# A change to a kernel

A Trainium2 kernel in Tile. Each change is traced through the code before it is run; then its result is given, and at the end why.

## The inputs

From the reference program:

~~~python
D_MODEL = 1024
BATCH = 1
SEQ = 1024
DEPTH = 1
N_Q_HEADS = 8
HEAD_DIM = 64
N_KV_GROUPS = 2
ATTN_WIDTH = N_Q_HEADS * HEAD_DIM
CMP_BLOCK = 32
CMP_STRIDE = 16
CMP_HIDDEN = 256
SEL_BLOCK = 64
SEL_TOPN = 16
WINDOW = 512
Q_BLOCK = 128
LRU_WIDTH = D_MODEL - ATTN_WIDTH
LRU_BLOCKS = 8
LRU_BLOCK_DIM = LRU_WIDTH // LRU_BLOCKS
CONV_WIDTH = 4
LRU_C = 8.0
IN_WIDTH = ATTN_WIDTH + 6 * N_KV_GROUPS * HEAD_DIM + 3 * N_Q_HEADS + 2 * LRU_WIDTH
D_FF = 2816
NORM_EPS = 1e-6
kernel_name = 'hymba_nsa_rglru_macaron_sandwich'
_drawn_inputs = setup_inputs
def setup_inputs(seed: int = 0) -> dict:
    key = jax.random.key(seed)
    keys = iter(jax.random.split(key, 40))
    def nrm(shape, scale):
        return jax.random.normal(next(keys), shape, jnp.float32) * scale
    def gain(n):
        return 1.0 + nrm((DEPTH, n), 0.02)
    D, L = D_MODEL, DEPTH
    u = jax.random.uniform(next(keys), (L, LRU_WIDTH), jnp.float32, minval=0.9, maxval=0.999)
    sig = u ** (1.0 / LRU_C)
    lru_lambda = jnp.log(sig) - jnp.log1p(-sig)
    return {
        'x': nrm((BATCH, SEQ, D), 1.0),
        'ffn1_pre_g': gain(D), 'ffn1_post_g': gain(D),
        'ffn1_w_gate': nrm((L, D, D_FF), D ** -0.5), 'ffn1_w_up': nrm((L, D, D_FF), D ** -0.5),
        'ffn1_w_down': nrm((L, D_FF, D), D_FF ** -0.5),
        'mix_pre_g': gain(D), 'mix_post_g': gain(D),
        'w_in': nrm((L, D, IN_WIDTH), D ** -0.5),
        'cmp_k_pe': nrm((L, CMP_BLOCK, HEAD_DIM), 0.1),
        'cmp_k_w1': nrm((L, CMP_BLOCK * HEAD_DIM, CMP_HIDDEN), (CMP_BLOCK * HEAD_DIM) ** -0.5),
        'cmp_k_w2': nrm((L, CMP_HIDDEN, HEAD_DIM), CMP_HIDDEN ** -0.5),
        'cmp_v_pe': nrm((L, CMP_BLOCK, HEAD_DIM), 0.1),
        'cmp_v_w1': nrm((L, CMP_BLOCK * HEAD_DIM, CMP_HIDDEN), (CMP_BLOCK * HEAD_DIM) ** -0.5),
        'cmp_v_w2': nrm((L, CMP_HIDDEN, HEAD_DIM), CMP_HIDDEN ** -0.5),
        'conv_w': nrm((L, CONV_WIDTH, LRU_WIDTH), CONV_WIDTH ** -0.5),
        'conv_b': nrm((L, LRU_WIDTH), 0.01),
        'lru_w_a': nrm((L, LRU_BLOCKS, LRU_BLOCK_DIM, LRU_BLOCK_DIM), LRU_BLOCK_DIM ** -0.5),
        'lru_b_a': nrm((L, LRU_WIDTH), 0.01),
        'lru_w_x': nrm((L, LRU_BLOCKS, LRU_BLOCK_DIM, LRU_BLOCK_DIM), LRU_BLOCK_DIM ** -0.5),
        'lru_b_x': nrm((L, LRU_WIDTH), 0.01),
        'lru_lambda': lru_lambda,
        'attn_out_g': gain(ATTN_WIDTH), 'lru_out_g': gain(LRU_WIDTH),
        'w_out': nrm((L, D, D), D ** -0.5),
        'ffn2_pre_g': gain(D), 'ffn2_post_g': gain(D),
        'ffn2_w_gate': nrm((L, D, D_FF), D ** -0.5), 'ffn2_w_up': nrm((L, D, D_FF), D ** -0.5),
        'ffn2_w_down': nrm((L, D_FF, D), D_FF ** -0.5),
    }
def setup_inputs(seed=0):
    import zlib
    import numpy as np
    out = dict(_drawn_inputs(seed))
    spreads = {}
    factors = {'ffn1_pre_g': 3.48,
     'ffn1_post_g': 5.428,
     'mix_pre_g': 3.009,
     'mix_post_g': 13.101,
     'cmp_k_pe': 8.0,
     'lru_b_a': 54.135,
     'lru_b_x': 41.422,
     'attn_out_g': 23.895,
     'lru_out_g': 25.622,
     'ffn2_pre_g': 19.656,
     'ffn2_post_g': 36.445,
     'cmp_v_pe': 5.31,
     'conv_b': 4.517}
    for name, (base, spread) in spreads.items():
        noise = np.random.default_rng([zlib.crc32(name.encode()), seed]).standard_normal(out[name].shape)
        drawn = base * np.exp(spread * noise) if base else spread * noise
        out[name] = __import__('jax').numpy.asarray(drawn.astype(out[name].dtype))
    for name, factor in factors.items():
        out[name] = (out[name] * factor).astype(out[name].dtype)
    return out
~~~

## The kernel

This version passes the check below.

~~~python
from contextlib import ExitStack
import concourse.bass as bass
import concourse.tile as tile
from concourse import mybir
from concourse._compat import with_exitstack
from concourse.masks import make_identity
F32 = mybir.dt.float32
F32R = mybir.dt.float32r
BF16 = mybir.dt.bfloat16
AF = mybir.ActivationFunctionType
OP = mybir.AluOpType
PSUM = bass.MemoryType.PSUM
DRAM = bass.MemoryType.DRAM
D = 1024
T = 1024
HT = 512
DFF = 2816
NH = 8
DH = 64
NC = 63
LRU = 512
EPS = 1e-6
NEG = -1.0e32
CAP = 1.0e28
NP = 11
WR, WH, WS = 4, 6, 3
EARLY = 2
PJ, SC, PT_, SB, PTB = 2, 3, 2, 4, 4
SKEW = 2
LAG = 2
GELU_C = 0.7978845608028654
COL = dict(q=0, kc=512, vc=640, ks=768, vs=896, kw=1024, vw=1152, gl=1280, xr=1304, xg=1816)
@with_exitstack
def layer(ctx: ExitStack, tc: tile.TileContext, I: dict, out: bass.AP):
    nc = tc.nc
    def pool(stack, name, **kw):
        kw.setdefault("reuse_waits", "tile")
        return stack.enter_context(tc.tile_pool(name=name, bufs=1, **kw))
    const = pool(ctx, "const")
    small = pool(ctx, "small")
    wp = pool(ctx, "wp")
    dram = pool(ctx, "dram", space=DRAM, reuse_waits="pool")
    tt = nc.vector.tensor_tensor
    idt = const.tile([128, 128], F32, name="idt")
    make_identity(nc, idt)
    mhalf = const.tile([128, 1], F32, name="mhalf")
    nc.vector.memset(mhalf, -0.5)
    ones = const.tile([128, 1], F32, name="ones")
    nc.vector.memset(ones, 1.0)
    banks = {}
    def psum(stack, name, *groups):
        banks.clear()
        for i, tags in enumerate(groups):
            pl = pool(stack, f"{name}{i}", space=PSUM)
            banks.update({tag: (pl, n) for tag, n in tags.items()})
    def ptile(tag):
        pl, n = banks[tag]
        return pl.tile([128, 512], F32, name=tag, bufs=n)
    def either(cycle=[]):
        names = [t for t in ("pa", "pb") if t in banks] or ["sc", "pt"]
        cycle.append(0)
        return ptile(names[len(cycle) % 2])
    plan = [("ffn1_pre_g", 8), ("mix_pre_g", 8), ("ffn2_pre_g", 8), ("attn_out_g", 4), ("lru_out_g", 4),
            ("conv_b", 4), ("lru_b_a", 4), ("lru_b_x", 4), ("lru_lambda", 4), ("conv_w", 16)]
    PCOL = {}
    par = const.tile([128, 64], F32, name="par")
    def load_params():
        rows = const.tile([64, 128], F32, name="rows")
        at = 0
        for name, n in plan:
            src = I[name][0]
            src = src.rearrange("w (k p) -> (w k) p", p=128) if name == "conv_w" else src.rearrange("(k p) -> k p", p=128)
            nc.gpsimd.dma_start(rows[at:at + n, :], src)
            PCOL[name] = at
            at += n
        pp = either()
        nc.tensor.transpose(pp[:, :64], rows, idt[:64, :64])
        nc.vector.tensor_copy(par, pp[:, :64])
    def pcol(name, k):
        return par[:, PCOL[name] + k:PCOL[name] + k + 1]
    def bcast_row(dst, vec, scale):
        nc.gpsimd.dma_start(dst, bass.AP(tensor=vec.tensor, offset=vec.offset, ap=[[0, 128], [1, D]]))
        if scale != 1.0:
            nc.vector.tensor_scalar(dst, dst, scale, None, op0=OP.mult)
    def stat(name, shape=(128, 1), bufs=8):
        return small.tile(list(shape), F32, name=name, bufs=bufs)
    def rsqrt_mean(ss, n):
        v = stat("v")
        nc.vector.tensor_scalar(v, ss, 1.0 / n, EPS, op0=OP.mult, op1=OP.add)
        r = stat("r")
        nc.gpsimd.tensor_tensor(r, v, mhalf, op=OP.pow)
        return r
    def rms_scale(src, pl):
        junk = pl.tile([128, D], BF16, name="junk")
        ss = stat("ss")
        nc.scalar.activation(junk, src, AF.Square, accum_out=ss)
        return rsqrt_mean(ss, D)
    def split(hi, lo, src, sc=None):
        if sc is None:
            nc.scalar.activation(hi, src, AF.Copy)
            tt(lo, src, hi.bitcast(F32), op=OP.subtract)
        else:
            nc.scalar.activation(hi, src, AF.Copy, scale=sc)
            nc.vector.scalar_tensor_tensor(lo, src, sc, hi.bitcast(F32), op0=OP.mult, op1=OP.subtract)
    def halves(src, n=512, eng=None):
        w = wp.tile([128, 2, 512], F32R, name="wh", bufs=WH)
        if eng is None:
            split(w[:, 0, :n], w[:, 1, :n], src)
        else:
            eng.tensor_copy(w[:, 0, :n], src)
            tt(w[:, 1, :n], src, w[:, 0, :n].bitcast(F32), op=OP.subtract)
        return w
    def raw():
        return wp.tile([128, 2, 512], F32, name="wr", bufs=WR)
    def mm3(p, a, b, start, stop):
        nc.tensor.matmul(p, a[0], b[0], start=start, stop=False)
        nc.tensor.matmul(p, a[0], b[1], start=False, stop=False)
        nc.tensor.matmul(p, a[1], b[0], start=False, stop=stop)
    def cols(w, k, n=128):
        return w[:, 0, k * n:(k + 1) * n], w[:, 1, k * n:(k + 1) * n]
    def transposed(rows, dt, tag=None):
        p = ptile(tag) if tag else either()
        for t in range(4):
            nc.tensor.transpose(p[:, t * 128:(t + 1) * 128], rows[t][:, dt * 128:(dt + 1) * 128], idt)
        return p
    def then(*gens):
        for g in gens:
            yield from g
    def residual(pl, h, f, g, src, dst, norm):
        for t in range(4):
            rs = slice(h * HT + t * 128, h * HT + (t + 1) * 128)
            x = pl.tile([128, D], F32, name="xres")
            nc.sync.dma_start(x, src[rs])
            r = rms_scale(f[t], pl)
            nc.vector.scalar_tensor_tensor(f[t], f[t], r, g, op0=OP.mult, op1=OP.mult)
            yield
            tt(f[t], f[t], x, op=OP.add)
            nc.sync.dma_start(dst[rs], f[t])
            if norm:
                r = rms_scale(f[t], pl)
                nc.vector.tensor_scalar(f[t], f[t], r, None, op0=OP.mult)
            yield
    def run(gen):
        for _ in gen:
            pass
    def merge(*gens):
        live = [[g, n, 0] for g, n in gens]
        while live:
            it = min(live, key=lambda v: (v[2] + 0.5) / v[1])
            it[2] += 1
            if it[2] > it[1] + 1 or next(it[0], live) is live:
                live.remove(it)
    def rows_of(pl, name):
        return [pl.tile([128, D], F32, name=f"{name}{t}") for t in range(4)]
    hid = dram.tile([2, NP, 2, 128, HT], F32, name="hid")
    spill = dram.tile([EARLY, 2, 2, 128, HT], F32, name="spill")
    turn = [0]
    class Ffn:
        def __init__(self, name, gname, wg, wu, wd, gpost, src, dst, norm):
            self.name, self.g = name, gname
            self.Wgu = [I[w][0].rearrange("(k p) f -> p k f", p=128) for w in (wg, wu)]
            self.Wd = I[wd][0].rearrange("(k p) d -> p k d", p=128)
            self.gpost, self.src, self.dst, self.norm = I[gpost][0], src, dst, norm
            self.XH, self.A, self.pair = {}, {}, {}
            self.sws, self.shid, self.sxc = ExitStack(), ExitStack(), ExitStack()
            self.ws = pool(self.sws, "ws" + name)
            self.xa, self.xf, self.xd, self.ap, self.at = (
                pool(self.shid, n + name) for n in ("xa", "xf", "xd", "ap", "at"))
        def hat(self, pl, i, k, a, b=None, op=None, eng=None):
            if b is not None:
                s = self.xf.tile([128, HT], F32, name="xs", bufs=2)
                eng.tensor_tensor(s, a, b, op=op)
                a = s
            x = self.XH[i, k] = pl.tile([128, 2, HT], F32R, name=f"xh{i}_{k}", tag=f"xh{i}_{k}")
            split(x[:, 0], x[:, 1], a)
        def part(self, rows, dt, h):
            p = transposed(rows, dt)
            if dt < 4:
                x = self.xf.tile([128, HT], F32, name=f"x{h}_{dt}")
            else:
                if h == 0:
                    self.pair[dt] = self.xd.tile([128, 2, HT], F32, name="xp", tag=f"xh6_{dt - 4}")
                x = self.pair[dt][:, h]
            nc.scalar.activation(x, p, AF.Copy, scale=pcol(self.g, dt))
            return x
        def build0(self, rows):
            A = self.A
            for k in range(4):
                for dt in (k, k + 4):
                    A[dt] = self.part(rows, dt, 0)
                self.hat(self.xa, 5, k, A[k], A[k + 4], OP.add, nc.vector)
                self.hat(self.xa, 3, k, A[k])
        def build1(self, rows, close):
            A, B = self.A, {}
            xb = pool(self.shid, "xb" + self.name)
            for k in range(4):
                B[k + 4] = self.part(rows, k + 4, 1)
                self.hat(xb, 1, k, A[k], B[k + 4], OP.add, nc.vector)
                yield
            for k in range(4):
                self.hat(xb, 7, k, A[k + 4], B[k + 4], OP.subtract, nc.gpsimd)
                B[k] = self.part(rows, k, 1)
                yield
            close()
            xc = pool(self.sxc, "xc" + self.name, side="right")
            for k in range(4):
                self.hat(xc, 4, k, B[k + 4])
                yield
            for k in range(4):
                self.hat(xc, 2, k, B[k], B[k + 4], OP.add, nc.vector)
                yield
            for k in range(4):
                self.hat(self.xd, 6, k, B[k], A[k], OP.subtract, nc.gpsimd)
                yield
        def wsum(self, a, b, op, every):
            s = self.ws.tile([128, 512], F32, name="ws", bufs=WS)
            turn[0] += 1
            (nc.vector if turn[0] % every == 0 else nc.gpsimd).tensor_tensor(s, a, b, op=op)
            return s
        def load(self, m, f, js=(0, 1)):
            r = {}
            for j in js:
                r[j] = raw()
                nc.sync.dma_start(r[j].rearrange("p a (k n) -> p (a k) n", k=4),
                                  self.Wgu[m][:, :, (f + j * NP) * 128:(f + j * NP + 1) * 128])
            return r
        def prod(self, i, a, b=None, op=None):
            w = halves(self.wsum(a, b, op, 5) if op else a)
            q = either()
            for k in range(4):
                mm3(q, cols(w, k), (self.XH[i, k][:, 0], self.XH[i, k][:, 1]), k == 0, k == 3)
            return q
        def keep(self, name):
            return self.ap.tile([128, HT], F32, name=name, bufs=2)
        def first(self, r):
            b12, b22 = r[1][:, 0], r[1][:, 1]
            a, b, d = self.keep("ca"), self.keep("cb"), self.keep("cd")
            nc.scalar.activation(a, self.prod(5, b22), AF.Copy)
            q = self.prod(3, b12, b22, OP.subtract)
            nc.scalar.activation(b, q, AF.Copy)
            tt(d, q, a, op=OP.add)
            return a, b, d
        def rest(self, r, a, b):
            b11, b21, b12, b22 = r[0][:, 0], r[0][:, 1], r[1][:, 0], r[1][:, 1]
            g = self.keep("cg")
            q = self.prod(1, b11, b22, OP.add)
            tt(g, q, a, op=OP.subtract)
            tt(b, q, b, op=OP.add)
            tt(g, self.prod(7, b21, b22, OP.add), g, op=OP.add)
            q = self.prod(4, b21, b11, OP.subtract)
            tt(g, q, g, op=OP.add)
            nc.scalar.activation(a, q, AF.Copy)
            yield 0, 0, g
            q = self.prod(2, b11)
            tt(a, q, a, op=OP.add)
            tt(b, b, q, op=OP.subtract)
            yield 1, 0, a
            tt(b, self.prod(6, b11, b12, OP.add), b, op=OP.add)
            yield 1, 1, b
        def silu(self, S, h, j, c):
            S[h, j] = self.at.tile([128, HT], F32, name=f"S{h}{j}")
            nc.scalar.activation(S[h, j], c, AF.Silu)
        def product(self, S, f, h, j, c):
            tt(S[h, j], S[h, j], c, op=OP.mult)
            nc.sync.dma_start(hid[h, f, j], S[h, j])
        def early(self):
            for f in range(EARLY):
                S = {}
                for m in range(2):
                    a, b, d = self.first(self.load(m, f, (1,)))
                    nc.sync.dma_start(spill[f, m, 0], a)
                    nc.sync.dma_start(spill[f, m, 1], b)
                    if m == 0:
                        self.silu(S, 0, 1, d)
                    else:
                        self.product(S, f, 0, 1, d)
                    yield
        def hidden(self):
            for f in range(NP):
                S = {}
                for m in range(2):
                    r = self.load(m, f)
                    if f < EARLY:
                        a, b = self.keep("ca"), self.keep("cb")
                        nc.sync.dma_start(a, spill[f, m, 0])
                        nc.sync.dma_start(b, spill[f, m, 1])
                        outs = []
                    else:
                        a, b, d = self.first(r)
                        outs = [(0, 1, d)]
                    for v in then(outs, self.rest(r, a, b)):
                        if m == 0:
                            self.silu(S, *v)
                        else:
                            self.product(S, f, *v)
        def down(self, under=None, beside=None):
            self.shid.close()
            self.sxc.close()
            sp, s1, s0, sh = (ExitStack() for _ in range(4))
            if under:
                under()
            rp = pool(sp, "rp" + self.name, side="right")
            f1 = {1: rows_of(pool(s1, "f1" + self.name, side="right"), "f1_")}
            f1[0] = rows_of(pool(s0, "f0" + self.name, side="right"), "f0_")
            hp = [pool(sh, "ha" + self.name), pool(sh, "hb" + self.name)]
            g = rp.tile([128, D], F32, name="gpost")
            bcast_row(g, self.gpost, 0.5)
            def res(h):
                return residual(rp, h, f1[h], g, self.src, self.dst, self.norm)
            self.products(hp, f1, lambda: run(res(0)), beside(f1[0]) if beside else ())
            sh.close()
            self.sws.close()
            return f1, res(1), sp, s1, s0
        def products(self, hp, f1, done, beside):
            Wd, T_ = self.Wd, {}
            def load(i, j, f):
                T_[i, j, f] = x = hp[(i, j) == (2, 2) or f > 7].tile([128, HT], F32, name=f"h{max(i, j)}{i * j}_{f}")
                nc.sync.dma_start(x, hid[i - 1, f, j - 1])
            XA = {1: ((1, 1), (2, 2), OP.add), 2: ((2, 1), (2, 2), OP.add), 3: ((1, 1),), 4: ((2, 2),),
                  5: ((1, 1), (1, 2), OP.add), 6: ((2, 1), (1, 1), OP.subtract), 7: ((1, 2), (2, 2), OP.subtract)}
            WB = {1: ((1, 1), (2, 2), OP.add), 2: ((1, 1),), 3: ((1, 2), (2, 2), OP.subtract),
                  4: ((2, 1), (1, 1), OP.subtract), 5: ((2, 2),), 6: ((1, 1), (1, 2), OP.add),
                  7: ((2, 1), (2, 2), OP.add)}
            AHEAD = {3: (2, 2), 4: (2, 1)}
            def prod(i, tag, side=()):
                X = [ptile(tag) for _ in range(4)]
                side = iter(side)
                for f in range(NP):
                    if i == 5:
                        load(1, 1, f)
                        load(1, 2, f)
                    v = XA[i]
                    t = [T_[*ij, f] for ij in v[:2]] if len(v) == 3 else T_[*v[0], f]
                    x = halves(self.wsum(*t, v[2], 4) if len(v) == 3 else t)
                    v, r = WB[i], raw()
                    if i in (6, 7):
                        nc.sync.dma_start(r, Wd[:, f + (i == 7) * NP].rearrange("p (j n) -> p j n", j=2))
                    else:
                        for n, (k, j) in enumerate(v[:2]):
                            nc.sync.dma_start(r[:, n], Wd[:, f + (k - 1) * NP, (j - 1) * 512:j * 512])
                    w = halves(self.wsum(r[:, 0], r[:, 1], v[2], 4) if len(v) == 3 else r[:, 0])
                    if i in AHEAD:
                        load(*AHEAD[i], f)
                    for t in range(4):
                        mm3(X[t], cols(x, t), (w[:, 0], w[:, 1]), f == 0, f == NP - 1)
                    next(side, None)
                for _ in side:
                    pass
                return X
            def L(h, t):
                return f1[h][t][:, 0:512]
            def R(h, t):
                return f1[h][t][:, 512:1024]
            for t, X in enumerate(prod(5, "pa")):
                nc.scalar.activation(L(0, t), X, AF.Copy)
            for t, X in enumerate(prod(3, "pb")):
                nc.scalar.activation(R(1, t), X, AF.Copy)
                tt(R(0, t), X, L(0, t), op=OP.add)
            for t, X in enumerate(prod(1, "pa")):
                tt(L(0, t), X, L(0, t), op=OP.subtract)
                tt(R(1, t), X, R(1, t), op=OP.add)
            for t, X in enumerate(prod(7, "pb")):
                tt(L(0, t), X, L(0, t), op=OP.add)
            for t, X in enumerate(prod(4, "pa")):
                tt(L(0, t), X, L(0, t), op=OP.add)
                nc.scalar.activation(L(1, t), X, AF.Copy)
            done()
            for t, X in enumerate(prod(2, "pb")):
                tt(L(1, t), X, L(1, t), op=OP.add)
                tt(R(1, t), R(1, t), X, op=OP.subtract)
            for t, X in enumerate(prod(6, "pa", beside)):
                tt(R(1, t), X, R(1, t), op=OP.add)
    X = I["x"][0]
    h1 = dram.tile([T, D], F32, name="h1")
    h2 = dram.tile([T, D], F32, name="h2")
    dq = [[dram.tile([128, 2, HT], F32, name=f"dq{h}{c}") for c in range(4)] for h in range(2)]
    dy = [[dram.tile([8, 128, 256], F32, name=f"dy{h}{pr}") for pr in range(2)] for h in range(2)]
    dl = [dram.tile([512, HT], F32, name=f"dl{h}") for h in range(2)]
    K2 = {which: dram.tile([128, T], F32, name="d" + which) for which in ("kc", "vc")}
    fps, sr1, sr0 = (ExitStack() for _ in range(3))
    psum(fps, "psf", dict(pa=4), dict(pb=4))
    F1 = Ffn("1", "ffn1_pre_g", "ffn1_w_gate", "ffn1_w_up", "ffn1_w_down", "ffn1_post_g", X, h1, True)
    r1p = pool(sr1, "r1", side="right")
    r0p = pool(sr0, "r0", side="right")
    def load_norm(pl, h):
        rows = rows_of(pl, "x")
        for t in range(4):
            nc.sync.dma_start(rows[t], X[h * HT + t * 128:h * HT + (t + 1) * 128])
        for t in range(4):
            r = rms_scale(rows[t], r1p)
            nc.vector.tensor_scalar(rows[t], rows[t], r, None, op0=OP.mult)
        return rows
    rows0 = load_norm(r0p, 0)
    load_params()
    F1.build0(rows0)
    rows1 = load_norm(r1p, 1)
    sr0.close()
    merge((F1.build1(rows1, sr1.close), 20), (F1.early(), 2 * EARLY))
    F1.hidden()
    def to_T(pl, rows, res, tag):
        for dt in range(8):
            p = transposed(rows, dt, tag)
            x = pl.tile([128, 2, HT], F32R, name=f"xT{dt}")
            split(x[:, 0], x[:, 1], p, pcol("mix_pre_g", dt))
            res.append(x)
            yield
    sxta, eps_ = ExitStack(), ExitStack()
    xT = [[], []]
    f1, res1, srp, sf1, sf0 = F1.down(lambda: xT.append(pool(sxta, "xta", side="right")),
                                      lambda rows: to_T(xT[2], rows, xT[0], "pb"))
    sf0.close()
    fps.close()
    psum(eps_, "pse", dict(sc=SC, av=1), dict(pj=PJ, pt=PT_))
    skv, sxtb, sep, slk, slp, scp = (ExitStack() for _ in range(6))
    kv = pool(skv, "kv")
    KA = kv.tile([128, 2, 2, T], F32R, name="KA")
    V = kv.tile([128, 8, 2, 2, 128], F32R, name="V")
    KC = kv.tile([128, 2, 64], F32R, name="KC")
    VC = kv.tile([64, 2, 128], F32R, name="VC")
    gates = kv.tile([128, 8, 24], F32, name="gates")
    DS = kv.tile([128, 1024], F32, name="DS")
    DW = kv.tile([128, 640], F32, name="DW")
    DC = kv.tile([128, 128], F32, name="DC")
    qsc = kv.tile([128, 4], F32, name="qsc")
    def tables():
        nc.vector.memset(KC.bitcast(F32)[:, :, 63:64], 0.0)
        nc.vector.memset(VC.bitcast(F32), 0.0)
        for h in range(NH):
            nc.vector.memset(qsc[(h % 2) * 64:(h % 2) * 64 + 64, h // 2:h // 2 + 1], 2.0 ** (h - 2))
        for tl, n, step, base in ((DS, 1024, 1, -896), (DW, 640, 1, -512), (DC, 128, 16, -865)):
            nc.gpsimd.iota(tl, pattern=[[step, n]], base=base, channel_multiplier=-1,
                           allow_small_or_imprecise_dtypes=True)
            nc.gpsimd.affine_select(tl, tl, pattern=[[-step, n]], compare_op=OP.is_ge, fill=NEG, base=-base,
                                    channel_multiplier=1)
        nc.gpsimd.affine_select(DW, DW, pattern=[[1, 640]], compare_op=OP.is_ge, fill=NEG, base=511 - 512,
                                channel_multiplier=-1)
    Win = I["w_in"][0].rearrange("(k p) f -> p k f", p=128)
    def pipeline(tasks):
        def prep(c):
            if c is None:
                return None
            c0, n = c
            r = raw()
            if n < 128:
                nc.sync.dma_start(r[:, 0, :8 * n].rearrange("p (k n) -> p k n", k=8), Win[:, :, c0:c0 + n])
                return halves(r[:, 0, :8 * n], 8 * n, nc.gpsimd)
            nc.sync.dma_start(r.rearrange("p a (k n) -> p (a k) n", k=4), Win[:, :, c0:c0 + n])
            return [halves(r[:, a], 512, nc.gpsimd) for a in range(2)]
        nxt = prep(tasks[0][0])
        for i, (_, steps) in enumerate(tasks):
            w = nxt
            if i + 1 < len(tasks):
                nxt = prep(tasks[i + 1][0])
            yield from steps(w)
    def at(name, c=0, n=128):
        return COL[name] + c * 128, n
    def chain(p, w, h):
        for dt in range(8):
            mm3(p, cols(w[dt // 4], dt % 4), (xT[h][dt][:, 0], xT[h][dt][:, 1]), dt == 0, dt == 7)
            yield
    def in_cmp(h, which):
        def steps(w):
            p = ptile("pj")
            yield from chain(p, w, h)
            c = ep.tile([128, HT], F32, name="cv")
            nc.scalar.activation(c, p, AF.Copy)
            nc.sync.dma_start(K2[which][:, h * HT:(h + 1) * HT], c)
        return at(which), steps
    def in_key(h, br):
        def steps(w):
            p = ptile("pj")
            yield from chain(p, w, h)
            tl = ep.tile([128, 2, HT], F32R, name="tl", bufs=2)
            split(tl[:, 0], tl[:, 1], p)
            for g in range(2):
                for j in range(2):
                    nc.sync.dma_start(KA.bitcast(F32)[j * 64:(j + 1) * 64, g, br, h * HT:(h + 1) * HT],
                                      tl.bitcast(F32)[g * 64:(g + 1) * 64, j, :])
        return at(("ks", "kw")[br]), steps
    def in_query(h, c):
        def steps(w):
            p = ptile("pj")
            yield from chain(p, w, h)
            tl = ep.tile([128, 2, HT], F32R, name="tl", bufs=2)
            split(tl[:, 0], tl[:, 1], p, qsc[:, c:c + 1])
            nc.sync.dma_start(dq[h][c], tl.bitcast(F32))
        return at("q", c), steps
    def in_val(h, b):
        def steps(w):
            p = ptile("pj")
            yield from chain(p, w, h)
            c = ep.tile([128, HT], F32, name="cv")
            nc.scalar.activation(c, p, AF.Copy)
            yield
            yield
            pt = ptile("pt")
            for t in range(4):
                nc.tensor.transpose(pt[:, t * 128:(t + 1) * 128], c[:, t * 128:(t + 1) * 128], idt)
            pv = pt.rearrange("p (t g d) -> p t g d", t=4, g=2)
            split(V[:, h * 4:h * 4 + 4, b, :, 0:64], V[:, h * 4:h * 4 + 4, b, :, 64:128], pv)
        return at(("vs", "vw")[b]), steps
    def in_gate(h):
        def steps(w):
            p = ptile("pj")
            for dt in range(8):
                mm3(p[:24], cols(w, dt, 24), (xT[h][dt][:, 0], xT[h][dt][:, 1]), dt == 0, dt == 7)
                yield
            c = ep.tile([128, HT], F32, name="cv")
            nc.scalar.activation(c[:24], p[:24], AF.Exp, scale=-1.0)
            yield
            yield
            pt = ptile("pt")
            for t in range(4):
                nc.tensor.transpose(pt[:, t * 24:(t + 1) * 24], c[:24, t * 128:(t + 1) * 128], idt[:24, :24])
            g = gates[:, h * 4:h * 4 + 4].rearrange("p t n -> p (t n)")
            nc.vector.tensor_scalar(g, pt[:, :96], 1.0, None, op0=OP.add)
            nc.vector.reciprocal(g, g)
        return at("gl", 0, 24), steps
    lk = pool(slk, "lk")
    hx = lk.tile([128, 4, 3], F32, name="hx")
    hst = lk.tile([128, 4], F32, name="hst")
    lc = lk.tile([128, 8, 4], F32, name="lc")
    ab, ey, s_, z_, acc_, mx, ncs, cs = (lc[:, i] for i in range(8))
    gw = lk.tile([128, 2, 2, 4, 128], F32R, name="gw")
    ep = pool(sep, "ep")
    def lru_constants(lp):
        nc.vector.memset(hx, 0.0)
        nc.vector.memset(hst, 0.0)
        lam = par[:, PCOL["lru_lambda"]:PCOL["lru_lambda"] + 4]
        nc.scalar.activation(ab, lam, AF.Abs)
        nc.scalar.activation(ey, ab, AF.Exp, scale=-1.0)
        nc.vector.tensor_scalar(s_, ey, 2.0, None, op0=OP.add)
        nc.vector.reciprocal(s_, s_)
        tt(s_, s_, ey, op=OP.mult)
        tt(z_, s_, s_, op=OP.mult)
        nc.vector.tensor_scalar(acc_, z_, 1.0 / 17, 1.0 / 15, op0=OP.mult, op1=OP.add)
        for d in (13, 11, 9, 7, 5, 3, 1):
            tt(acc_, acc_, z_, op=OP.mult)
            nc.vector.tensor_scalar(acc_, acc_, 1.0 / d, None, op0=OP.add)
        tt(acc_, acc_, s_, op=OP.mult)
        nc.vector.tensor_scalar(mx, lam, -1.0, 0.0, op0=OP.mult, op1=OP.max)
        nc.vector.scalar_tensor_tensor(acc_, acc_, 2.0, mx, op0=OP.mult, op1=OP.add)
        nc.vector.tensor_scalar(ncs, acc_, 8.0, None, op0=OP.mult)
        nc.vector.tensor_scalar(cs, acc_, -8.0, None, op0=OP.mult)
        for j, name in enumerate(("lru_w_a", "lru_w_x")):
            graw = lp.tile([128, 4, 128], F32, name="asq")
            nc.vector.memset(graw, 0.0)
            src = I[name][0].rearrange("(c b) d e -> b d c e", b=2)
            for b in range(2):
                nc.sync.dma_start(graw[b * 64:(b + 1) * 64, :, b * 64:(b + 1) * 64], src[b])
            split(gw[:, j, 0], gw[:, j, 1], graw)
    class Lru:
        def __init__(self, lp, h):
            self.lp, self.h = lp, h
            self.r = lk.tile([128, 4, HT], F32, name="lr")
            self.i, self.xc = (lp.tile([128, 4, HT], F32, name=n) for n in ("li", "lxc"))
            self.xs = {}
        def conv(self, c):
            def steps(w):
                p = ptile("pj")
                yield from chain(p, w, self.h)
                xr = self.lp.tile([128, 3 + HT], F32, name="xr")
                nc.vector.tensor_copy(xr[:, 0:3], hx[:, c])
                nc.scalar.activation(xr[:, 3:], p, AF.Copy)
                nc.vector.tensor_copy(hx[:, c], xr[:, HT:HT + 3])
                xc = self.xc[:, c]
                nc.vector.tensor_scalar(xc, xr[:, 3:], pcol("conv_w", 12 + c), pcol("conv_b", c),
                                        op0=OP.mult, op1=OP.add)
                for w in (2, 1, 0):
                    nc.vector.scalar_tensor_tensor(xc, xr[:, w:w + HT], pcol("conv_w", w * 4 + c), xc,
                                                   op0=OP.mult, op1=OP.add)
                xs = self.xs[c] = ep.tile([128, 2, HT], F32R, name="tl", bufs=2)
                split(xs[:, 0], xs[:, 1], xc)
            return at("xr", c), steps
        def gate(self, c):
            def steps(_):
                xs = self.xs[c]
                for j, bn, to in ((0, "lru_b_a", self.r), (1, "lru_b_x", self.i)):
                    p = ptile("pj")
                    mm3(p, (gw[:, j, 0, c], gw[:, j, 1, c]), (xs[:, 0], xs[:, 1]), True, True)
                    nc.scalar.activation(to[:, c], p, AF.Identity, bias=pcol(bn, c))
                    yield
            return None, steps
        def scan(self):
            r, i, xc = self.r, self.i, self.xc
            for g in (r, i):
                nc.scalar.activation(g, g, AF.Sigmoid)
            yield
            for c in range(4):
                nc.gpsimd.tensor_tensor(xc[:, c], xc[:, c], i[:, c], op=OP.mult)
                nc.scalar.activation(i[:, c], r[:, c], AF.Exp, scale=cs[:, c:c + 1])
                nc.scalar.activation(r[:, c], r[:, c], AF.Tanh, scale=ncs[:, c:c + 1])
                yield
                nc.vector.tensor_scalar(r[:, c], r[:, c], 0.0, None, op0=OP.max)
                a2 = self.lp.tile([128, HT], F32, name="asq")
                nc.scalar.activation(a2, i[:, c], AF.Square)
                nc.vector.scalar_tensor_tensor(r[:, c], a2, 1.0, r[:, c], op0=OP.add, op1=OP.mult)
                yield
            nc.scalar.activation(r, r, AF.Sqrt)
            yield
            for c in range(4):
                tt(xc[:, c], xc[:, c], r[:, c], op=OP.mult)
                nc.vector.tensor_tensor_scan(r[:, c], i[:, c], xc[:, c], hst[:, c:c + 1], op0=OP.mult, op1=OP.add)
                nc.vector.tensor_copy(hst[:, c:c + 1], r[:, c, HT - 1:HT])
                yield
        def out(self, c):
            def steps(w):
                p = ptile("pj")
                yield from chain(p, w, self.h)
                gelu(p, (128, HT), lk, self.r[:, c], self.r[:, c])
                nc.sync.dma_start(dl[self.h][c * 128:(c + 1) * 128], self.r[:, c])
            return at("xg", c), steps
    def gelu(p, shape, tp, out_, half):
        sq = tp.tile(list(shape), F32, name="gq")
        nc.scalar.activation(sq, p, AF.Square)
        nc.vector.tensor_scalar(sq, sq, 0.044715, 1.0, op0=OP.mult, op1=OP.add)
        tt(sq, sq, p, op=OP.mult)
        nc.scalar.activation(sq, sq, AF.Tanh, scale=GELU_C)
        nc.vector.scalar_tensor_tensor(sq, sq, 1.0, p, op0=OP.add, op1=OP.mult)
        if half is None:
            nc.vector.tensor_scalar(out_, sq, 0.5, None, op0=OP.mult)
        else:
            nc.vector.scalar_tensor_tensor(out_, half, 0.5, sq, op0=OP.mult, op1=OP.mult)
    def compress(cp, which, pe, w1, w2):
        pr = cp.tile([16, 128], F32, name="pr")
        nc.sync.dma_start(pr, pe.rearrange("(j r) d -> j (r d)", r=2))
        pp = ptile("pt")
        nc.tensor.transpose(pp[:, :16], pr, idt[:16, :16])
        peT = cp.tile([128, 2, 8], F32, name="peT")
        nc.vector.tensor_copy(peT.rearrange("p a j -> p (a j)"), pp[:, :16])
        AL = [cp.tile([128, 2, 8, 2 * NC], F32R, name="AL", bufs=2) for _ in range(2)]
        for g in range(2):
            kk = cp.tile([128, T], F32, name="kk")
            for r in range(2):
                nc.sync.dma_start(kk[r * 64:(r + 1) * 64], K2[which][g * 64:(g + 1) * 64])
            for a in range(2):
                A2 = cp.tile([128, 8, NC], F32, name="A2", bufs=2)
                for r in range(2):
                    src = kk[r * 64:(r + 1) * 64].rearrange("p (n s) -> p n s", s=2)[:, :, r]
                    tt(A2[r * 64:(r + 1) * 64], src.rearrange("p (n j) -> p j n", j=8)[:, :, a:a + NC],
                       peT[r * 64:(r + 1) * 64, a, :, None].to_broadcast([64, 8, NC]), op=OP.add)
                split(AL[a][:, 0, :, g * NC:(g + 1) * NC], AL[a][:, 1, :, g * NC:(g + 1) * NC], A2)
                yield
        W1 = w1.rearrange("(j p) n -> p j n", p=128)
        def prep(j):
            r = raw()
            nc.sync.dma_start(r.rearrange("p a (k n) -> p (a k) n", k=2), W1[:, j:j + 4, :])
            return [halves(r[:, x], 512, nc.gpsimd) for x in range(2)]
        nxt = prep(0)
        yield
        yield
        ph = ptile("pj")
        for j0 in range(0, 16, 4):
            ws = nxt
            for x in range(2):
                for k in range(2):
                    j = j0 + x * 2 + k
                    st = [AL[j // 8][:, y, j % 8] for y in range(2)]
                    mm3(ph[:2 * NC, :256], st, cols(ws[x], k, 256), j == 0, j == 15)
                if x == 0 and j0 < 12:
                    nxt = prep(j0 + 4)
                yield
        yield
        hc = cp.tile([128, 256], F32, name="hc")
        gelu(ph[:2 * NC, :256], (2 * NC, 256), cp, hc[:2 * NC], None)
        hT = cp.tile([128, 2, 2, 128], F32R, name="hT")
        for f in range(2):
            pt = ptile("pt")
            nc.tensor.transpose(pt[:, :2 * NC], hc[:2 * NC, f * 128:(f + 1) * 128], idt[:2 * NC, :2 * NC])
            split(hT[:, 0, f, :2 * NC], hT[:, 1, f, :2 * NC], pt[:, :2 * NC])
        r = raw()
        nc.sync.dma_start(r[:, 0, :128].rearrange("p (k n) -> p k n", k=2), w2.rearrange("(k p) n -> p k n", p=128))
        w = halves(r[:, 0, :128], 128)
        if which == "kc":
            pk = ptile("pt")
            for f in range(2):
                mm3(pk[:64, :2 * NC], cols(w, f, 64), (hT[:, 0, f, :2 * NC], hT[:, 1, f, :2 * NC]), f == 0, f == 1)
            tl = cp.tile([64, 2, 2 * NC], F32R, name="ktl")
            split(tl[:, 0], tl[:, 1], pk[:64, :2 * NC])
            for j in range(2):
                nc.sync.dma_start(KC.bitcast(F32)[j * 64:(j + 1) * 64, :, 0:NC],
                                  tl.bitcast(F32)[:, j].rearrange("p (g n) -> p g n", g=2))
        else:
            for g in range(2):
                pk = ptile("pt")
                gs = slice(g * NC, (g + 1) * NC)
                for f in range(2):
                    mm3(pk[:NC, :64], (hT[:, 0, f, gs], hT[:, 1, f, gs]), cols(w, f, 64), f == 0, f == 1)
                split(VC[:NC, g, 0:64], VC[:NC, g, 64:128], pk[:NC, :64])
    lp = pool(slp, "lp")
    lru = Lru(lp, 0)
    tables()
    lru_constants(lp)
    merge((pipeline([in_key(0, 0), in_key(0, 1), in_cmp(0, "kc"), in_cmp(0, "vc"), lru.conv(0), lru.conv(1),
                     lru.gate(0), lru.conv(2), lru.gate(1), lru.conv(3), lru.gate(2), in_query(0, 0), lru.gate(3)]), 82), (res1, 20))
    merge((pipeline([in_val(0, 0), in_val(0, 1), in_gate(0), in_query(0, 1),
                     in_query(0, 2), in_query(0, 3)]), 60), (lru.scan(), 30))
    slp.close()
    xtb = pool(sxtb, "xtb")
    run(to_T(xtb, f1[1], xT[1], "pt"))
    sf1.close()
    srp.close()
    cp = pool(scp, "cp")
    run(pipeline([in_cmp(1, "kc"), in_cmp(1, "vc")]))
    merge((pipeline([lru.out(c) for c in range(4)] + [in_key(1, 0), in_key(1, 1)]), 48),
          (then(compress(cp, "kc", I["cmp_k_pe"][0], I["cmp_k_w1"][0], I["cmp_k_w2"][0]),
                compress(cp, "vc", I["cmp_v_pe"][0], I["cmp_v_w1"][0], I["cmp_v_w2"][0])), 30))
    scp.close()
    sxta.close()
    lp = pool(slp, "lp1")
    lru = Lru(lp, 1)
    def branches(i):
        nsel, nwin = 128 * (i + 1), min(128 * (i + 1), 640)
        return (64, nsel, nwin)
    def front(ap, u):
        h, hd, pr = u["at"]
        g, slope = hd // 4, 2.0 ** -(hd + 1)
        Q = ap.tile([128, 2, 256], F32R, name="Q", bufs=3)
        for r in range(2):
            nc.sync.dma_start(Q.bitcast(F32)[r * 64:(r + 1) * 64],
                              dq[h][hd // 2][(hd % 2) * 64:(hd % 2) * 64 + 64, :, pr * 256:(pr + 1) * 256])
        sums = stat("sums", (128, 2, 3))
        nmax = stat("nmax", (128, 2, 3))
        u["S"] = S = {}
        for br in range(3):
            for k in range(2):
                i = h * 4 + pr * 2 + k
                ts = slice(k * 128, (k + 1) * 128)
                n = branches(i)[br]
                end = 128 * (i + 1)
                rhs, tab, w = ((KC[:, g], DC[:, 56 - 8 * i:120 - 8 * i], 64),
                               (KA[:, g, 0, 0:end], DS[:, 1024 - end:], 512 + 512 * h),
                               (KA[:, g, 1, end - n:end], DW[:, 640 - n:], 512 + 128 * h))[br]
                s = ap.tile([128, w], F32, name=f"s{br}", bufs=SB)
                nm = nmax[:, k, br:br + 1]
                for a in range(0, n, 512):
                    b = min(a + 512, n)
                    p = ptile("sc")
                    nc.tensor.matmul(p[:, :b - a], Q[:, 0, ts], rhs[:, a:b], start=True, stop=False)
                    nc.tensor.matmul(p[:, :b - a], Q[:, 1, ts], rhs[:, a:b], start=False, stop=True)
                    if a:
                        m0, nm = nm, stat("nm2")
                    nc.vector.tensor_tensor_reduce(s[:, a:b], p[:, :b - a], tab[:, a:b], -slope,
                                                   m0 if a else CAP, OP.add, OP.min, nm)
                    yield
                nc.scalar.activation(s[:, :n], s[:, :n], AF.Exp, scale=-1.0, bias=nm, accum_out=sums[:, k, br:br + 1])
                S[k, br] = s
        cf = stat("cf", (128, 2, 3))
        nc.vector.tensor_scalar(cf, sums, 1e-30, None, op0=OP.max)
        nc.vector.reciprocal(cf, cf)
        i0 = h * 4 + pr * 2
        tt(cf, cf, gates[:, i0:i0 + 2, hd * 3:hd * 3 + 3], op=OP.mult)
        for br in range(3):
            for k in range(2):
                n = branches(i0 + k)[br]
                nc.gpsimd.tensor_scalar(S[k, br][:, :n], S[k, br][:, :n], cf[:, k, br:br + 1], 1.0,
                                        op0=OP.mult, op1=OP.mult)
    def pieces(i0):
        runs = []
        for br in (1, 2):
            for j in range(i0 + 2):
                ks = [k for k in range(2) if j <= i0 + k and (br == 1 or j >= i0 + k - 4)]
                if ks:
                    runs.append((br, j, ks[0], len(ks)))
        runs.sort(key=lambda v: -v[3])
        res = [[(0, 0, 0, 2)]]
        for v in runs:
            if len(res) == 1 or sum(x[3] for x in res[-1]) + v[3] > 4:
                res.append([])
            res[-1].append(v)
        return res
    def back(ap, u):
        h, hd, pr = u["at"]
        g, S = hd // 4, u["S"]
        i0 = h * 4 + pr * 2
        av = ptile("av")
        work = pieces(i0)
        late = []
        def values(wi, runs, PT, npart):
            at = 0
            for ri, (br, j, k0, nk) in enumerate(runs):
                lhs = V[:, j, br - 1, g] if br else VC[:, g]
                for y in range(2):
                    nc.tensor.matmul(av[:, k0 * 128:(k0 + nk) * 128], lhs, PT[:npart, y, at:at + nk * 128],
                                     start=(wi == 0 and y == 0),
                                     stop=(wi == len(work) - 1 and ri == len(runs) - 1 and y == 1))
                at += nk * 128
        for wi, runs in enumerate(work):
            pt = ptile("pt")
            PT = ap.tile([128, 2, 512], F32R, name="PT", bufs=PTB)
            npart = 128 if runs[0][0] else 64
            at = 0
            for br, j, k0, nk in runs:
                for k in range(k0, k0 + nk):
                    lo_ = max(0, i0 + k - 4) if br == 2 else 0
                    nc.tensor.transpose(pt[:npart, at:at + 128], S[k, br][:, (j - lo_) * npart:(j - lo_ + 1) * npart],
                                        idt)
                    at += 128
            split(PT[:npart, 0, :at], PT[:npart, 1, :at], pt[:npart, :at])
            late.append((wi, runs, PT, npart))
            if len(late) > LAG:
                values(*late.pop(0))
            yield
        for v in late:
            values(*v)
        o = ap.tile([128, 256], F32, name="avo", bufs=2)
        nc.scalar.activation(o, av[:, :256], AF.Copy)
        nc.sync.dma_start(dy[h][pr][hd], o)
    def attention(ap, units, filler, quota):
        for n in range(len(units) + SKEW):
            gens = []
            if n < len(units):
                h, _, pr = units[n]["at"]
                gens.append((front(ap, units[n]), sum(-(-m // 512) for k in range(2) for m in branches(h * 4 + pr * 2 + k))))
            if n >= SKEW:
                u = units[n - SKEW]
                gens.append((back(ap, u), len(pieces(u["at"][0] * 4 + u["at"][2] * 2))))
            gens.append((filler, quota))
            merge(*gens)
        run(filler)
    Wo = I["w_out"][0].rearrange("(k p) d -> p k d", p=128)
    def out_group(om, h, grp, m, first, ts=(0, 4)):
        n = (ts[1] - ts[0]) * 128
        ys = []
        sq = om.tile([128, HT], F32, name="ysq")
        for f in range(4):
            y = om.tile([128, 2, HT], F32, name="ya")
            if grp == 0:
                for pr in range(ts[0] // 2, ts[1] // 2):
                    at_ = pr * 256 - ts[0] * 128
                    for e in range(2):
                        nc.sync.dma_start(y[e * 64:(e + 1) * 64, :, at_:at_ + 256],
                                          dy[h][pr][2 * f + e].rearrange("(j d) t -> d j t", j=2))
                nc.gpsimd.tensor_tensor(y[:, 0, :n], y[:, 0, :n], y[:, 1, :n], op=OP.add)
            else:
                nc.sync.dma_start(y[:, 0, :n], dl[h][f * 128:(f + 1) * 128, ts[0] * 128:ts[1] * 128])
            yh = om.tile([128, 2, HT], F32R, name="yh", bufs=4)
            split(yh[:, 0, :n], yh[:, 1, :n], y[:, 0, :n], pcol(("attn_out_g", "lru_out_g")[grp], f))
            if f == 0:
                nc.scalar.activation(sq[:, :n], y[:, 0, :n], AF.Square)
            else:
                nc.scalar.activation(y[:, 0, :n], y[:, 0, :n], AF.Square)
                nc.gpsimd.tensor_tensor(sq[:, :n], sq[:, :n], y[:, 0, :n], op=OP.add)
            ys.append(yh)
            yield
        ps = ptile("pj")
        for t in range(n // 128):
            nc.tensor.matmul(ps[:, t:t + 1], sq[:, t * 128:(t + 1) * 128], ones, start=True, stop=True)
        ssb = stat("ssb", (128, 4))
        nc.vector.tensor_copy(ssb[:, :n // 128], ps[:, :n // 128])
        rs = [rsqrt_mean(ssb[:, t:t + 1], 512) for t in range(n // 128)]
        for dh in range(2):
            w = []
            for f in range(0, 4, 2):
                r = raw()
                nc.sync.dma_start(r, Wo[:, grp * 4 + f:grp * 4 + f + 2, dh * 512:(dh + 1) * 512])
                w += [halves(r[:, k], 512, nc.gpsimd) for k in range(2)]
            for t in range(n // 128):
                p = ptile("pj")
                for f in range(4):
                    mm3(p, cols(ys[f], t), (w[f][:, 0], w[f][:, 1]), f == 0, f == 3)
                    yield
                d = m[ts[0] + t][:, dh * 512:(dh + 1) * 512]
                if first if isinstance(first, bool) else first[t]:
                    nc.scalar.activation(d, p, AF.Copy, scale=rs[t])
                else:
                    nc.vector.scalar_tensor_tensor(d, p, rs[t], d, op0=OP.mult, op1=OP.add)
    sat0, sat1, som, soy, sm0, sm1 = (ExitStack() for _ in range(6))
    ap = pool(sat0, "at0", side="right")
    attention(ap, [{"at": (0, hd, pr)} for hd in range(NH) for pr in range(2)], pipeline(
        [in_val(1, 0), in_val(1, 1), in_gate(1), lru.conv(0), lru.conv(1), lru.gate(0), lru.conv(2), lru.gate(1),
         lru.conv(3), lru.gate(2), in_query(1, 0), lru.gate(3), in_query(1, 1), (None, lambda _: lru.scan()),
         in_query(1, 2), in_query(1, 3)] + [lru.out(c) for c in range(4)]), 8)
    for s in (slp, sxtb, sep, slk, sat0):
        s.close()
    ap = pool(sat1, "at1")
    om = pool(som, "om", side="right")
    gm = om.tile([128, D], F32, name="gpost")
    bcast_row(gm, I["mix_post_g"][0], 1.0)
    m1 = rows_of(pool(sm1, "m1", side="right"), "m")
    oy = pool(soy, "oy", side="right")
    m0 = rows_of(pool(sm0, "m0", side="right"), "m")
    def res(h, m):
        return residual(om, h, m, gm, h1, h2, True)
    attention(ap, [{"at": (1, hd, pr)} for pr in range(2) for hd in range(NH)], then(
        out_group(oy, 0, 1, m0, True), out_group(oy, 0, 0, m0, False), res(0, m0),
        out_group(oy, 1, 0, m1, True, (0, 2))), 6)
    sat1.close()
    skv.close()
    F2 = Ffn("2", "ffn2_pre_g", "ffn2_w_gate", "ffn2_w_up", "ffn2_w_down", "ffn2_post_g", h2, out, False)
    F2.build0(m0)
    run(out_group(oy, 1, 1, m1, (False, False, True, True)))
    run(out_group(oy, 1, 0, m1, False, (2, 4)))
    sm0.close()
    soy.close()
    def close():
        for s in (sm1, som):
            s.close()
    merge((then(res(1, m1), F2.build1(m1, close)), 28), (F2.early(), 2 * EARLY))
    eps_.close()
    fps = ExitStack()
    psum(fps, "psg", dict(pa=4), dict(pb=4))
    F2.hidden()
    _, res1, srp, sf1, sf0 = F2.down()
    run(res1)
    sf0.close()
    sf1.close()
    srp.close()
    fps.close()
_INS = ['x', 'ffn1_pre_g', 'ffn1_post_g', 'ffn1_w_gate', 'ffn1_w_up', 'ffn1_w_down', 'mix_pre_g', 'mix_post_g',
        'w_in', 'cmp_k_pe', 'cmp_k_w1', 'cmp_k_w2', 'cmp_v_pe', 'cmp_v_w1', 'cmp_v_w2', 'conv_w', 'conv_b',
        'lru_w_a', 'lru_b_a', 'lru_w_x', 'lru_b_x', 'lru_lambda', 'attn_out_g', 'lru_out_g', 'w_out',
        'ffn2_pre_g', 'ffn2_post_g', 'ffn2_w_gate', 'ffn2_w_up', 'ffn2_w_down']
def kernel(**inputs):
    import numpy as np
    import concourse.bacc as bacc
    from concourse.bass_utils import run_bass_kernel_spmd
    nc = bacc.Bacc("TRN2", target_bir_lowering=False, num_devices=1)
    arrays, aps = {}, {}
    for name in _INS:
        a = np.ascontiguousarray(inputs[name])
        arrays["in_" + name] = a
        aps[name] = nc.dram_tensor("in_" + name, a.shape, mybir.dt.from_np(a.dtype), kind="ExternalInput").ap()
    out = nc.dram_tensor("out_0", (1, T, D), F32, kind="ExternalOutput").ap()
    with tile.TileContext(nc, schedule_with_timeline_sim=True) as tc:
        layer(tc, aps, out[0])
    r = run_bass_kernel_spmd(nc, [arrays], core_ids=[0])
    return r.results[0]["out_0"]
~~~

## The check

Each version is built for the chip and then run in the instruction-level simulator with its race detector on. The run must end, and the outputs must be finite and agree with the reference within bounds. A version can fail by a data race, a semaphore race, a deadlock, NaN or inf, wrong values, a read of memory that it has not written, or a refusal by the build. The simulator fills memory that was never written with NaN and refuses most reads of bytes that still belong to an earlier tile. Tile gives a tile its slot at its first write; tiles of one tag take their slots in the order in which the code first writes them, while other ready work may be reordered; a deadlock over slots is found when the kernel is built.

## Change 1, to the kernel above

~~~diff
--- before.py
+++ after.py
@@ -25,6 +25,7 @@
 NP = 11
 WR, WH, WS = 4, 6, 3
 EARLY = 2
+IDLE = 2
 PJ, SC, PT_, SB, PTB = 2, 3, 2, 4, 4
 SKEW = 2
 LAG = 2
@@ -70,7 +71,7 @@
         for name, n in plan:
             src = I[name][0]
             src = src.rearrange("w (k p) -> (w k) p", p=128) if name == "conv_w" else src.rearrange("(k p) -> k p", p=128)
-            nc.gpsimd.dma_start(rows[at:at + n, :], src)
+            nc.scalar.dma_start(rows[at:at + n, :], src)
             PCOL[name] = at
             at += n
         pp = either()
@@ -843,6 +844,8 @@
                 nc.gpsimd.tensor_tensor(sq[:, :n], sq[:, :n], y[:, 0, :n], op=OP.add)
             ys.append(yh)
             yield
+        for _ in range(IDLE):
+            yield
         ps = ptile("pj")
         for t in range(n // 128):
             nc.tensor.matmul(ps[:, t:t + 1], sq[:, t * 128:(t + 1) * 128], ones, start=True, stop=True)
@@ -861,7 +864,7 @@
                     mm3(p, cols(ys[f], t), (w[f][:, 0], w[f][:, 1]), f == 0, f == 3)
                     yield
                 d = m[ts[0] + t][:, dh * 512:(dh + 1) * 512]
-                if first if isinstance(first, bool) else first[t]:
+                if first[ts[0] + t]:
                     nc.scalar.activation(d, p, AF.Copy, scale=rs[t])
                 else:
                     nc.vector.scalar_tensor_tensor(d, p, rs[t], d, op0=OP.mult, op1=OP.add)
@@ -883,14 +886,14 @@
     def res(h, m):
         return residual(om, h, m, gm, h1, h2, True)
     attention(ap, [{"at": (1, hd, pr)} for pr in range(2) for hd in range(NH)], then(
-        out_group(oy, 0, 1, m0, True), out_group(oy, 0, 0, m0, False), res(0, m0),
-        out_group(oy, 1, 0, m1, True, (0, 2))), 6)
+        out_group(oy, 0, 1, m0, [True] * 4), out_group(oy, 0, 0, m0, [False] * 4), res(0, m0),
+        out_group(oy, 1, 0, m1, [True] * 4, (0, 2))), 6)
     sat1.close()
     skv.close()
     F2 = Ffn("2", "ffn2_pre_g", "ffn2_w_gate", "ffn2_w_up", "ffn2_w_down", "ffn2_post_g", h2, out, False)
     F2.build0(m0)
-    run(out_group(oy, 1, 1, m1, (False, False, True, True)))
-    run(out_group(oy, 1, 0, m1, False, (2, 4)))
+    run(out_group(oy, 1, 1, m1, [False, False, True, True]))
+    run(out_group(oy, 1, 0, m1, [False] * 4, (2, 4)))
     sm0.close()
     soy.close()
     def close():
~~~

### Trace

1. The hunks in order.
   - `IDLE = 2` is a new module constant.
   - In `load_params`, ten loads of the const tile `rows` move from `nc.gpsimd` to `nc.scalar`. `rows` is [64,128] fp32 and the destination slices do not change.
   - In `out_group`, two bare yields go in after the four-trip `f` loop and before `ps = ptile("pj")`. Live across them are `ysq` and four `yh` tiles.
   - The test that chooses between overwriting and adding into `m[...]` becomes `first[ts[0] + t]`.
   - Five callers now pass lists of four: three in the second attention's filler and two through `run`.

2. Does the load from the scalar queue obey the DMA rules? Each source is an fp32 input and `rows` is F32, so nothing is cast or accumulated. The Trainium skill's page on DMA ties cast and accumulate to GpSimd, and puts plain copies on SP or ACT. The view `"w (k p) -> (w k) p"` has a w stride of 512 and a k stride of 128 with k=4, so it merges to 16 rows of stride 128. Each row is 128 contiguous floats. The largest load has 16 descriptors per side plus completion, far below 65,535 per engine.

3. Do the slices still cover `rows`? The plan gives 8+8+8+4+4+4+4+4+4+16 = 64. `at` starts at 0, 8, 16, 24, 28, 32, 36, 40, 44 and 48, and the last slice is 48:64. The slices are disjoint, with no hole for NaN to enter the transpose. `PCOL` is set by the same `at`.

4. Could the transpose read `rows` before all ten loads land? Completion on one queue is not FIFO; several loads use fewer than 16 engines (8 rows give k = 8, 4 rows give k = 4). The reader is `nc.tensor.transpose(pp[:, :64], rows, idt[:64, :64])`, which reads the whole tile. Tile records an overlap with each of the ten writes and derives a semaphore wait for each from the tile's access history. For the transpose, the change of issuer changes which DMA processor those waits name. No hand-written semaphore is involved, so no count can go out of date.

5. Can the ACT queue now block itself? Ahead of or among the loads stand `rms_scale`'s Square activations, which wait for `nc.sync.dma_start(rows[t], ...)` and, through `junk`'s single slot, for the Square before. The first ACT instructions that need `par` are the `AF.Copy, scale=pcol(...)` calls in `part`. They depend on `tensor_copy`, then the transpose, then the loads, and they are written after `load_params`. The loads have no producer and `rows` is a first-use const tile. Nothing ahead of a load waits on that load, so no cycle forms.

6. GpSimd loses ten DMA issues. Did any wait go with them that something else used? Around them stand `make_identity` and `rsqrt_mean`'s pow, and each of those has tracked operands (`idt`, `mhalf`, `v`). Neither touches `rows`, so no edge of theirs is lost.

7. Indexing in `out_group`. Before, a bool was used as it stood and a tuple was indexed by `t`.
   - `(oy, 0, 1, m0, [True] * 4)`: ts=(0,4), indices 0..3, all True as before.
   - `(oy, 0, 0, m0, [False] * 4)`: indices 0..3, all False; `m0` was filled by the call before.
   - `(oy, 1, 0, m1, [True] * 4, (0, 2))`: indices 0 and 1, True, which fills m1[0] and m1[1].
   - `(oy, 1, 1, m1, [False, False, True, True])`: ts[0]=0, so `ts[0] + t` equals `t`. It adds into m1[0..1], filled above, and overwrites m1[2..3].
   - `(oy, 1, 0, m1, [False] * 4, (2, 4))`: t=0,1 give indices 2,3, in range and False. It adds into m1[2..3], just written.

   Every tile is overwritten once before its add, in both column halves, since the test does not depend on `dh`. A bool left in any call would fail on subscripting; the printed calls number five and all are converted.

8. The yields shift the filler against the attention units. How many steps? A full group now takes 4+2+2·4·4 = 38, previously 36. `res` takes 8. The third group takes 4+2+2·2·4 = 22. The total is 38+38+8+22 = 106, previously 100. `merge` drops a generator once its count exceeds quota+1, so the filler gets 7 advances per unit. There are 16+SKEW = 18 merges, giving 126 advances, so it ends inside the loop. Any leftover would be taken by `run(filler)` before `sat1.close()`.

9. Does the third group read `dy[1][0]` before it is written? Units run pr=0 for hd 0..7, then pr=1. The back of unit 7 is in merge n=9, and its `nc.sync.dma_start(dy[h][pr][hd], o)` is traced there. The third group starts after 84 advances, at merge n = 84/7 = 12; before the change it was 80/7, merge 11. Both follow n=9, and the delay widens the margin. Tile then orders the DRAM read after the writes. The first two groups read `dl[0]` and `dy[0]`, completed before this attention begins. The last two read `dl[1]` and `dy[1]`, whose writers are traced before them.

10. Can the shift create a wait cycle over slots? The filler takes `pj` (2 banks), `ya`, `ysq`, `yh`, `wr`, `wh`, `ssb`, `v`, `r`, `ss`, `xres`, `junk` and the row tiles of `m0` and `m1`. `front` and `back` take `sc`, `pt`, `av`, `Q`, `s0..s2`, `PT`, `avo`, `sums`, `nmax`, `nm2` and `cf`. No tag is common, so the order within each tag is what it was. Four `yh` are live against bufs=4, four `wh` per `dh` against six, and four `r` against eight. The next group's first `yh` is written after the previous group's last matmul in code order, so its slot is released by instructions already traced.

11. `sq` and PSUM across the pause. `sq` is complete before the yields, and its single slot is next written by a later group, after the `ps` matmuls in program order. `ps` is requested after the yields, so no bank is held during them. Its columns use `start=True, stop=True` with no accumulation, so clearing the bank's bits does not harm column values already written.

12. In the two direct calls `run(out_group(...))`, the extra yields are drained by `run` and emit nothing. `res`, F2's `build1` and the quota 28 are outside `out_group`. No tile changes size, so no space sum moves.

13. Weighing: no fault was found. The riskiest new access is the set of ten ACT-issued writes to `rows`, closed by the whole-tile read in the transpose, which gives Tile an edge to each write. Next is the shifted read of `dy[1][0]`, closed by merge 12 against merge 9. The forecast is that the version builds, ends and agrees with the reference.

Verdict before the run: it passes the check (chance of passing: 95 in 100).

### Result

The version passed the check.

## Why change 1 passed

A near version produced NaN or inf:

~~~text
NonfiniteError: dy10_90 has 32768 nan elements, 100%
~~~

From that version to this one:

~~~diff
--- before.py
+++ after.py
@@ -26,4 +26,5 @@
 WR, WH, WS = 4, 6, 3
 EARLY = 2
+IDLE = 2
 PJ, SC, PT_, SB, PTB = 2, 3, 2, 4, 4
 SKEW = 2
@@ -391,6 +392,6 @@
             nc.vector.tensor_scalar(rows[t], rows[t], r, None, op0=OP.mult)
         return rows
+    rows0 = load_norm(r0p, 0)
     load_params()
-    rows0 = load_norm(r0p, 0)
     F1.build0(rows0)
     rows1 = load_norm(r1p, 1)
@@ -844,19 +845,12 @@
             ys.append(yh)
             yield
-        rs = []
-        def scales():
-            ps = ptile("pt")
-            for t in range(n // 128):
-                nc.tensor.matmul(ps[:, t:t + 1], sq[:, t * 128:(t + 1) * 128], ones, start=True, stop=True)
-            ssb = stat("ssb", (128, 4))
-            nc.vector.tensor_copy(ssb[:, :n // 128], ps[:, :n // 128])
-            rs.extend(rsqrt_mean(ssb[:, t:t + 1], 512) for t in range(n // 128))
-        def put(dh, t, p):
-            d = m[ts[0] + t][:, dh * 512:(dh + 1) * 512]
-            if first[ts[0] + t]:
-                nc.scalar.activation(d, p, AF.Copy, scale=rs[t])
-            else:
-                nc.vector.scalar_tensor_tensor(d, p, rs[t], d, op0=OP.mult, op1=OP.add)
-        wait = []
+        for _ in range(IDLE):
+            yield
+        ps = ptile("pj")
+        for t in range(n // 128):
+            nc.tensor.matmul(ps[:, t:t + 1], sq[:, t * 128:(t + 1) * 128], ones, start=True, stop=True)
+        ssb = stat("ssb", (128, 4))
+        nc.vector.tensor_copy(ssb[:, :n // 128], ps[:, :n // 128])
+        rs = [rsqrt_mean(ssb[:, t:t + 1], 512) for t in range(n // 128)]
         for dh in range(2):
             w = []
@@ -870,11 +864,9 @@
                     mm3(p, cols(ys[f], t), (w[f][:, 0], w[f][:, 1]), f == 0, f == 3)
                     yield
-                wait.append((dh, t, p))
-                if (dh, t) == (0, 0):
-                    continue
-                if (dh, t) == (0, 1):
-                    scales()
-                while wait:
-                    put(*wait.pop(0))
+                d = m[ts[0] + t][:, dh * 512:(dh + 1) * 512]
+                if first[ts[0] + t]:
+                    nc.scalar.activation(d, p, AF.Copy, scale=rs[t])
+                else:
+                    nc.vector.scalar_tensor_tensor(d, p, rs[t], d, op0=OP.mult, op1=OP.add)
     sat0, sat1, som, soy, sm0, sm1 = (ExitStack() for _ in range(6))
     ap = pool(sat0, "at0", side="right")
@@ -896,5 +888,5 @@
     attention(ap, [{"at": (1, hd, pr)} for pr in range(2) for hd in range(NH)], then(
         out_group(oy, 0, 1, m0, [True] * 4), out_group(oy, 0, 0, m0, [False] * 4), res(0, m0),
-        out_group(oy, 1, 0, m1, [True] * 4, (0, 2))), 8)
+        out_group(oy, 1, 0, m1, [True] * 4, (0, 2))), 6)
     sat1.close()
     skv.close()
~~~

The riskiest place is the third filler group's read of `dy[h][pr][2 * f + e]` for half 1, `pr` 0. Tile can order a read only after writes already traced, a rule drawn from how the code is traced. `back` traces head 7's `nc.sync.dma_start(dy[h][pr][hd], o)` at its end, in merge n=9.

`merge` drops the filler when `it[2] > it[1] + 1`, so it advances quota+1 times per merge. Here the final argument is 6, giving 7 advances. The first groups and `res` take 38+38+8 = 84, so the third group's four loads are advances 85 to 88, all in merge n=12.

The near version had quota 8 and no idle yields: 9 advances per merge and 36+36+8 = 80 first. Its loads are advances 81 to 84. Advance 81 closes n=8. Advance 84, which reads heads 6 and 7, is the third in n=9, before `back` reaches head 7's write.

The message names `dy10_90`, which is `dy[1][0]`, and 32768 elements, which is one head's 128 by 256, all NaN. Head 7 is likely the one, as the message does not name it. Adding only the idle yields at quota 8 would put that load at advance 88, still in n=9 and before the write (not run). The quota is what protects.

On a chip. No chip run of this version is shown, and a pass in the simulator leaves that open.

The trace in hindsight. The forecast was right. Step 9 decided it: it placed the third group at merge 12 against the last write of `dy[1][0]` in merge 9, using step 8's counts of 38, 38 and 8 yields and 7 advances. Recounting gives the same numbers. The pass also settles, for the build and simulator only, the ten scalar-queue loads and the slot order of step 10. Step 4 rests on Tile's tracking of overlapping writes rather than on a printed wait.

To carry over. When yields or a quota change in generators interleaved by `merge`, count the advances per merge and check that every DRAM read is still traced after the write it needs, since a read traced first gets no edge to that write.
